# A change to a kernel

A Trainium2 kernel in raw Bass. Each change is traced through the code before it is run; then its result is given, and at the end why.

## The inputs

From the reference program:

~~~python
D_MODEL = 1024
BATCH = 1
SEQ = 256
DEPTH = 1
DEC_BATCH = 1
DEC_SEQ = 512
PAST_LEN = 128
POOL_WINDOWS = (2, 4, 8, 16)
N_POOL_GROUPS = 4
POOL_GROUP_DIM = D_MODEL // 8
POOL_DIM = N_POOL_GROUPS * POOL_GROUP_DIM
N_ATT_HEADS = 8
ATT_HEAD_DIM = D_MODEL // (2 * N_ATT_HEADS)
ATT_V_DIM = 2 * ATT_HEAD_DIM
ATT_DIM = N_ATT_HEADS * ATT_V_DIM
QKV_DIM = 3 * ATT_DIM
IN_DIM = POOL_DIM + QKV_DIM
ROPE_THETA = 10000.0
Q_BLOCK = 128
N_BRANCHES = 2
PEER_HEADS = 8
PEER_KEYS = 128
PEER_EXPERTS = PEER_KEYS * PEER_KEYS
PEER_TOPK = 16
PEER_KEY_DIM = 128
PEER_HALF = PEER_KEY_DIM // 2
TOKEN_CHUNK = 128
NORM_EPS = 1e-6
kernel_name = "hybrid_pool_diffattn_peer_encoder"
_drawn_inputs = setup_inputs
def setup_inputs(seed: int = 0) -> dict:
    key = jax.random.key(seed)
    ks = jax.random.split(key, 32)
    f32 = jnp.float32
    nrm = lambda k, shape, s: jax.random.normal(k, shape, dtype=f32) * s
    L, D = DEPTH, D_MODEL
    return {
        "x_prompt": nrm(ks[0], (BATCH, SEQ, D), 1.0),
        "x_sample": nrm(ks[1], (DEC_BATCH, DEC_SEQ, D), 1.0),
        "c_prompt": nrm(ks[2], (BATCH, D), 1.0),
        "c_sample": nrm(ks[3], (DEC_BATCH, D), 1.0),
        "w_ada": nrm(ks[4], (L, D, 6 * D), D ** -0.5),
        "b_ada": nrm(ks[5], (L, 6 * D), 0.02),
        "g_norm1": 1.0 + nrm(ks[6], (L, D), 0.02),
        "w_in": nrm(ks[7], (L, D, IN_DIM), D ** -0.5),
        "pool_w": nrm(ks[8], (L, N_POOL_GROUPS, POOL_GROUP_DIM, POOL_GROUP_DIM), POOL_GROUP_DIM ** -0.5),
        "pool_scale": 1.0 + nrm(ks[9], (L, POOL_DIM), 0.1),
        "w_pool_out": nrm(ks[10], (L, POOL_DIM, D), POOL_DIM ** -0.5),
        "lam_q1": nrm(ks[11], (L, ATT_HEAD_DIM), 0.1),
        "lam_k1": nrm(ks[12], (L, ATT_HEAD_DIM), 0.1),
        "lam_q2": nrm(ks[13], (L, ATT_HEAD_DIM), 0.1),
        "lam_k2": nrm(ks[14], (L, ATT_HEAD_DIM), 0.1),
        "g_sub": 1.0 + nrm(ks[15], (L, ATT_V_DIM), 0.02),
        "w_att_out": nrm(ks[16], (L, ATT_DIM, D), ATT_DIM ** -0.5),
        "w_gate": nrm(ks[17], (L, D, N_BRANCHES * D), D ** -0.5),
        "b_gate": nrm(ks[18], (L, N_BRANCHES * D), 0.02),
        "w_out": nrm(ks[19], (L, D, D), D ** -0.5),
        "g_norm2": 1.0 + nrm(ks[20], (L, D), 0.02),
        "w_peer_q": nrm(ks[21], (L, D, PEER_HEADS * PEER_KEY_DIM), D ** -0.5),
        "peer_keys": nrm(ks[22], (L, PEER_HEADS, 2, PEER_KEYS, PEER_HALF), PEER_HALF ** -0.5),
        "peer_u": nrm(ks[23], (L, PEER_EXPERTS, D), D ** -0.5),
        "peer_v": nrm(ks[24], (L, PEER_EXPERTS, D), PEER_HEADS ** -0.5),
        "g_final": 1.0 + nrm(ks[25], (D,), 0.02),
    }
def setup_inputs(seed=0):
    import zlib
    import numpy as np
    out = dict(_drawn_inputs(seed))
    spreads = {}
    factors = {'g_norm1': 3.728,
     'lam_k1': 3.525,
     'lam_q2': 3.7,
     'lam_k2': 4.762,
     'g_sub': 15.879,
     'b_gate': 7.79,
     'g_norm2': 9.541,
     'g_final': 7.405}
    for name, (base, spread) in spreads.items():
        noise = np.random.default_rng([zlib.crc32(name.encode()), seed]).standard_normal(out[name].shape)
        drawn = base * np.exp(spread * noise) if base else spread * noise
        out[name] = __import__('jax').numpy.asarray(drawn.astype(out[name].dtype))
    for name, factor in factors.items():
        out[name] = (out[name] * factor).astype(out[name].dtype)
    return out
~~~

## The kernel

This version passes the check below. Parts that the changes do not touch are left out, as marked.

~~~python
from contextlib import ExitStack
import numpy as np
import concourse.bass as bass
from concourse import mybir
F32 = mybir.dt.float32
F32R = mybir.dt.float32r
U32 = mybir.dt.uint32
ALU = mybir.AluOpType
ACT = mybir.ActivationFunctionType
AX = mybir.AxisListType
P = 128
D = 1024
KC = D // P
HEADS = 8
HALF = 64
TOPK = 16
SEQS = (256, 512)
# ... lines 18 to 22 left out
LROW = SMAX + 2 * PAD
STAGE = 32
# ... lines 25 to 32 stand in the diff
         (2, 6), (2, 7))
TILE = KC * P
# ... lines 35 to 42 left out
SPLIT_TILES = SPLIT_HEAD[0] * HEADS + 2 * KC
SCORES_AT = (0, 3, 5, 7, 9, 12)
LATE = 4 + 3 * HEADS + 2 * KC
# ... lines 46 to 51 left out
def after(eng, sem, n):
    if isinstance(n, int) and n <= 0:
        return
    eng.wait_ge(sem, n)
def build(nc, consts, params, rope, keys, pool_w, g_final, x_t, weights, c_rows, table, rows_in, outs):
    with ExitStack() as ctx:
        def sb(name, shape, dt=F32):
            return ctx.enter_context(nc.sbuf_tensor(name, shape, dt))
# ... lines 60 to 70 left out
        gate_zero = gate_cells.rearrange("(c p m n) a -> c p m (n a)", c=2 * ZEROS, p=P, n=2 * P)
        act_dram = scratch("act_scratch", P, P, SEQS[1])
        cst = sb("cst", [P, C_N])
# ... lines 74 to 77 left out
        mod = sb("mod", [P, 48, 2])
        scl = sb("scl", [P, 2, 2, KC])
        modsum = sb("modsum", [P, 2, 2])
        small = sb("small", [P, 16])
        gsub = sb("gsub", [P, 1])
        nlam = sb("nlam", [P, 1])
        score_in = sb("score_in", [P, 2, 2, P])
        best, besti, bestf = sb("best", [P, 2, TOPK]), sb("besti", [P, 2, TOPK], U32), sb("bestf", [P, 2, TOPK])
        cand = sb("cand", [P, 2, TOPK, TOPK])
        pair = sb("pair", [P, TOPK])
# ... lines 88 to 93 stand in the diff
        n_hi, n_lo = (n_memory.enter_context(nc.sbuf_tensor(n, [P, KC, SMAX], F32R)) for n in ("n_hi", "n_lo"))
        n_memory.close()
        f_x1b, f_yb = sb("f_x1b", [P, 4, D]), sb("f_yb", [P, 4, D])
# ... lines 97 to 143 left out
        keybd = lay(HEADS, 2 * P)
# ... lines 145 to 147 left out
        x1tok = lay(2, D)
        gt2row = lay(D)
# ... lines 150 to 164 stand in the diff
                             for n in ("hot1", "hot2", "hot2g"))
        hot_memory.close()
        c_hi, c_lo = sb("c_hi", [P, 2, SMAX], F32R), sb("c_lo", [P, 2, SMAX], F32R)
# ... lines 168 to 170 left out
        late = whole(staged[:])[:, 0:5 * D].rearrange("p (x n) -> p x n", x=5)
# ... lines 172 to 184 left out
        scaled, n_rounded, n_split = sem("scaled"), sem("n_rounded"), sem("n_split")
        n_shifted = sem("n_shifted")
        z_rounded, z_split = sem("z_rounded"), sem("z_split")
        h2_rounded, h2_split = sem("h2_rounded"), sem("h2_split")
# ... lines 189 to 201 left out
        x1_turned, x1_copied, x1_stored = sem("x1_turned"), sem("x1_copied"), [sem("x1_stored0"), sem("x1_stored1")]
        keys_in, pq_done, pq_copied, keyed, keyed_copied = (
            sem("keys_in"), sem("pq_done"), sem("pq_copied"), sem("keyed"), sem("keyed_copied"))
        scores_stored = [sem("scores_stored0"), sem("scores_stored1")]
# ... lines 206 to 209 left out
        score_loaded, score_free = [sem("score_loaded%d" % i) for i in range(3)], sem("score_free")
# ... lines 211 to 215 left out
        zero_ready, zeroed = sem("zero_ready"), sem("zeroed")
# ... lines 217 to 219 left out
        raw_in = [sem("raw_in%d" % i) for i in range(4)]
        hi_ready, lo_ready, tile_done = sem("hi_ready"), sem("lo_ready"), sem("tile_done")
# ... lines 222 to 245 left out
        def at_of(s):
            b, n = PAIRS[s // 2]
            return (2 + s % 2, n) if b == 2 else (b, 2 * n + s % 2)
        def scattered_before(s):
# ... lines 250 to 256 stand in the diff
        def slots_of(k):
# ... lines 258 to 284 stand in the diff
            return (4 + 2 * tb) % 8
        zbanks = ((0, 2, 1, 3), (7, 4, 5, 6))
        ubase = [ADA_RING + g * UNITS_GROUP for g in range(2)]
        qbase = [0, HEADS * SEQS[0] // P]
        tbase = [0, SEQS[0] // P]
        @block.sync
        def _(sp):
# ... lines 292 to 294 left out
            def load_tile(K):
                after(sp, lo_ready, K - 3)
                n = K // P
                sp.dma_start(raw[:, K % 4, :], table[K % P, :, n * D:(n + 1) * D]).then_inc(raw_in[K % 4], 16)
# ... lines 299 to 304 left out
            for g, S in enumerate(SEQS):
# ... lines 306 to 311 left out
                if g == 0:
                    sp.dma_start(hbuf[:, :, 0:S], x_t[g]).then_inc(x_landed, 16)
                    for x, home in enumerate((ovar, obuf)):
                        sp.dma_start(home.rearrange("p k n -> p (k n)"), weights[ADA_RING + x]).then_inc(ada_in[x], 16)
                    constants_of(g)
                b = ubase[g]
                def clear(c):
                    sp.dma_start(gate_zero[c + ZEROS], score_in[:, 1].rearrange("p a n -> p (a n)").unsqueeze(1).broadcast_to(
                        (P, 8, 2 * P))).then_inc(zeroed, 16)
# ... lines 321 to 346 left out
                sp.wait_ge(z_done, HEADS * (g + 1))
# ... lines 348 to 351 left out
                for tb in range(S // P):
                    sp.wait_ge(x1_copied, tbase[g] + tb + 1)
                    sp.dma_start(x1_dram[tbase[g] + tb], x1tok[:, tb % 2, :]).then_inc(x1_stored[tb % 2], 16)
                if g + 1 < len(SEQS):
                    sp.wait_ge(x1_copied, tbase[g] + S // P)
                    sp.wait_ge(scaled, 2 * KC)
# ... lines 358 to 361 left out
                for h in range(HEADS):
                    sp.wait_ge(keyed_copied, 8 * g + h + 1)
                    dst = score_dram.rearrange("(t h) p n -> h p t n", h=HEADS)[h, :, tbase[g]:tbase[g] + S // P, :]
                    sp.dma_start(dst, sc[:, h % 2, 0:2 * S].rearrange("p (t n) -> p t n", n=2 * P)
                                 ).then_inc(scores_stored[h % 2], 16)
# ... lines 367 to 372 stand in the diff
                        sp.dma_start(xg_dram[x], xg_row[:, x, :]).then_inc(xg_stored, 16)
                for j in range(2):
# ... lines 375 to 389 stand in the diff
                sp.dma_start(act_dram[k], act_out[:, k % 4, :]).then_inc(act_stored[k % 4], 16)
            def load_gates(i, half):
                after(sp, coef_ready, 4 * i - 4)
# ... lines 393 to 399 left out
            def load_act(i, t):
                after(sp, c_lo_ready, 4 * i + (t - 3))
# ... lines 402 to 415 stand in the diff
                    for half in range(2):
                        sp.wait_ge(gates_stored[half], 16 * STEPS // 16)
                    first_gates(0, gate_early)
                if k == P - 2:
                    for half in range(2):
                        sp.wait_ge(scattered[half], 16 * TOPK * HEADS)
# ... lines 422 to 428 left out
            def step(i, t, half, last=False):
                if not last:
                    K = 4 * i + (P + 4 + t)
                    sp.wait_ge(lo_ready, K - 3)
                    sp.dma_start(raw[:, t, :], table[bass.ds(4 * i + (t + 4), 1), :, D:2 * D].rearrange("a p n -> (a p) n")
                                 ).then_inc(raw_in[t], 16)
# ... lines 435 to 468 left out
        def _(pe):
            mm = nc.tensor.matmul
            pe.wait_ge(consts_in, 32)
            for g, S in enumerate(SEQS):
# ... lines 473 to 542 left out
                def head(h, par_, do_proj, do_att):
# ... lines 544 to 548 left out
                    def scores(j):
                        if j == 0:
                            for x in "qk":
                                after(pe, roped[x], hg)
                        after(pe, expd_ready, q0 + j - two)
                        if two and j and (not isinstance(h, int) or h >= 3):
                            pe.wait_ge(o_var, hg - 2)
                        o = 1 - par_
                        for m in range(2):
                            r = slice(HALF * m, HALF * m + HALF)
                            last = mm(score_bank(j, m), qk[r, o, 0, j * P:(j + 1) * P], qk[r, o, 1, 0:S],
                                      start=True, stop=True)
                        last.then_inc(scored, 1)
# ... lines 562 to 570 left out
                    def project(x, i, bank, free_sem=None, free_n=0, part=(0, 1)):
                        after(pe, free_sem, free_n)
# ... lines 573 to 612 left out
                    else:
                        turn_v()
                        gate_part(0, 0, (0, 4))
                        pe.wait_ge(copied["v"], 8 * g + HEADS)
# ... lines 617 to 637 left out
                    else:
                        mix_groups(2)
                        pe.wait_ge(roped["k"], 8 * g + HEADS)
# ... lines 641 to 724 left out
                pe.wait_ge(x1_copied, tbase[g] + B)
# ... lines 726 to 741 left out
                for h in range(HEADS):
# ... lines 743 to 747 left out
                    if g:
                        late_product(h % 2, KC + h, h2_split).then_inc(pq_done, 1)
                    else:
                        product(h % 2, wtile(u, h % 4), obuf, normed=h == 0).then_inc(pq_done, 1)
                    if g == 0 and h in (3, 5):
                        x = h // 2 - 1
                        pe.wait_ge(gt2_copied, g + 1)
                        after(pe, xg_copied, x)
# ... lines 756 to 761 left out
                key_scores(HEADS - 1)
# ... lines 763 to 767 left out
            def score(k, n):
                pe.wait_ge(lo_ready, k + 1)
# ... lines 770 to 776 stand in the diff
                pe.wait_ge(lo_ready, k + (P + 1))
# ... lines 778 to 782 left out
                last.then_inc(tile_done, 1)
# ... lines 784 to 790 stand in the diff
                pe.wait_ge(sel_copied, taken)
# ... lines 792 to 794 left out
                after(pe, g_copied, s - 1)
# ... lines 796 to 799 left out
            def turn_block(stage):
                pe.wait_ge(sel_ready, stage)
                after(pe, g_copied, 32 * (stage - 1) - 1)
                for x in range(3):
                    last = nc.tensor.transpose(ps[:, 2, x * P:(x + 1) * P],
                                               sel[:, x, 0:P], ident)
# ... lines 806 to 808 left out
            def scores(tiles):
                for k in tiles:
                    score(k, k)
                    if k in TURN_AT:
# ... lines 813 to 832 stand in the diff
                for m in range(6):
# ... lines 834 to 836 left out
            pe.wait_ge(lo_ready, 2 * P)
            pe.wait_ge(c_lo_ready, P)
            for tb in range(4):
                for k in (P - 2, P - 1):
                    last = combine_block(k, tb, False, k == P - 1)
# ... lines 842 to 847 stand in the diff
            for x in range(2):
# ... lines 849 to 851 left out
            for g, S in enumerate(SEQS):
# ... lines 853 to 872 left out
                def shift(n, dst, c):
                    act.wait_ge(scaled, KC * (2 * g + n) + c + 1)
# ... lines 875 to 877 left out
                def split_weights(j, u, i, later=0):
                    act.wait_ge(unit_in[u % 2], 16 * later + 16 * (u // 2 + 1))
                    o = (u % 2) * UNIT + i * TILE
                    nc.scalar.copy(w_hi[:, j, :], ring[:, o:o + TILE]).then_inc(w_hi_ready, 1)
                if g == 0:
                    for c in range(KC):
                        act.wait_ge(scaled, c + 1)
# ... lines 885 to 889 left out
                for c in range(4):
                    act.wait_ge(p_done, 4 * g + c + 1)
                    nc.scalar.copy(pbuf[:, c, PAD:PAD + S], ps[:, c % 2, 0:S]).then_inc(p_copied, 1)
# ... lines 893 to 896 left out
                def root_variance(x):
                    half = ovar[:, x * HEADS // 2:(x + 1) * HEADS // 2, 0:S]
                    act.wait_ge(o_var, 8 * g + (x + 1) * HEADS // 2)
                    A(half, half, ACT.Sqrt).then_inc(o_rstd, 1)
                def load_ada(u, half, home, x):
                    src = weights[bass.ds(u, 1), :, half * UNIT // 2:(half + 1) * UNIT // 2]
                    act.dma_start(home, src.rearrange("a p (k n) -> (a p) k n", k=KC)).then_inc(ada_in[x], 16)
# ... lines 904 to 907 left out
                def head(h, par_, do_proj, do_att):
# ... lines 909 to 928 left out
                    def raw_out(x, i, bank):
                        act.wait_ge(proj[x], hg + 1)
                        if x == "v":
                            after(act, v_turned, hg)
                            nc.scalar.copy(vh[:, 0, 0:S], ps[:, bank, 0:S]).then_inc(vt_copied, 1)
                        else:
                            after(act, roped[x], hg)
                            nc.scalar.copy(qkraw[:, i, 0:S], ps[:, bank, 0:S]).then_inc(copied[x], 1)
# ... lines 937 to 953 left out
                    if do_att:
# ... lines 955 to 961 left out
                        nc.scalar.copy(vh[:, 1, 0:S], ps[:, 7 - 2 * two, 0:S]).then_inc(copied["v"], 1)
# ... lines 963 to 1001 left out
                    if do_att:
# ... lines 1003 to 1008 left out
                        nc.scalar.copy(dst, ps[:, 1, 0:S]).then_inc(o_copied, 1)
# ... lines 1010 to 1026 left out
                def round_z(c):
                    act.wait_ge(z_ready, 8 * g + c + 1)
                    nc.scalar.copy(n_hi[:, c, 0:S], zbuf[:, c, 0:S]).then_inc(z_rounded, 1)
# ... lines 1030 to 1056 left out
                def x1_out(t):
                    act.wait_ge(x1_turned, tbase[g] + t + 1)
                    if t >= 2:
                        act.wait_ge(x1_stored[t % 2], 16 * ((tbase[g] + t) // 2))
                    nc.scalar.copy(x1tok[:, t % 2, :].rearrange("p (a n) -> p a n", a=2),
                                   ps[:, 6:8, :]).then_inc(x1_copied, 1)
                act.wait_ge(var_ready, 2 * g + 2)
                A(rstd[:, 0:S], rstd[:, 0:S], ACT.Sqrt).then_inc(rstd_ready, 1)
                for c in range(KC + g):
# ... lines 1066 to 1069 left out
                    if g and c:
                        act.wait_ge(norm_done, KC * g + c)
                        nc.scalar.copy(n_hi[:, c - 1, 0:S], obuf[:, c - 1, 0:S]).then_inc(h2_rounded, 1)
                act.wait_ge(gt2_done, g + 1)
                nc.scalar.copy(gt2row.rearrange("p (a n) -> p a n", a=2), ps[:, 6:8, :]).then_inc(gt2_copied, 1)
                for h in range(HEADS + 1):
                    if h < HEADS:
                        act.wait_ge(pq_done, 8 * g + h + 1)
                        if h >= 2:
                            act.wait_ge(keyed, 8 * g + h - 1)
# ... lines 1080 to 1085 stand in the diff
                        nc.scalar.copy(xg_row[:, x, :].rearrange("p (a n) -> p a n", a=2), ps[:, 6:8, :]
                                       ).then_inc(xg_copied, 1)
                    if h:
                        m = h - 1
                        act.wait_ge(keyed, 8 * g + h)
                        if m >= 2:
                            act.wait_ge(scores_stored[m % 2], 16 * (4 * g + m // 2))
                        bank = 2 + 2 * (m % 2)
# ... lines 1094 to 1103 stand in the diff
                A(act_out[:, k % 4, :], ps[:, score_bank(k), :], ACT.Gelu).then_inc(gelu_done, 1)
            def split_coef(k, t):
                act.wait_ge(coef_ready, k + 1)
                act.wait_ge(tile_done, k + (P - 1))
                copy(c_hi[:, t % 2, :], act_in[:, t % 4, :]).then_inc(c_hi_ready, 1)
            def spread_hot(s):
                col = 4 * (s % 32)
                after(act, g_done, s - 1)
                for x in range(4):
                    if s < 32:
                        A(hot1[:, s % 2, x, :], iota, ACT.Abs, bias=sel_n[:, 0, col + x:col + x + 1])
                    A(hot2[:, s % 2, x, :], iota, ACT.Abs, bias=sel_n[:, 1, col + x:col + x + 1])
            def scale_hot(s):
                col = 4 * (s % 32)
# ... lines 1118 to 1124 left out
            def copy_gates(s):
                Q, col = s // 8, 4 * (s % 8)
# ... lines 1127 to 1134 left out
            def exp_block(b0, nb, n):
                act.wait_ge(shifted, n)
                v = sel[:, 2, b0 * P:(b0 + nb) * P]
                A(v, v, ACT.Exp).then_inc(exped, 1)
            def take_block(stage):
# ... lines 1140 to 1143 left out
                copy(sel_t[:], turned_)
                A(sel_n[:], turned_, ACT.Copy, scale=-1.0)
                act.drain()
# ... lines 1147 to 1153 stand in the diff
                after(act, row_used, j - 3)
                A(dot[:, t:t + 1], dot[:, t:t + 1], ACT.Gelu)
                act.drain()
# ... lines 1157 to 1164 stand in the diff
                split_tile(k + 2)
# ... lines 1166 to 1172 stand in the diff
                if k - 1 in TURN_AT:
                    take_block(1 + TURN_AT.index(k - 1))
# ... lines 1175 to 1179 left out
                        copy_gates(s - 1)
# ... lines 1181 to 1187 stand in the diff
            gelu(P - 1)
            split_coef(0, 0)
# ... lines 1190 to 1195 left out
            def turn(i, t, last=False):
                if 4 * i + t < P - 2:
                    split_tile(P + 4 * i + t + 2)
# ... lines 1199 to 1225 left out
        def _(dve):
            V = nc.vector
            tt, ts, stt = V.tensor_tensor, V.tensor_scalar, V.scalar_tensor_tensor
            iota16 = iota[:, 0:TOPK]
            square = (P, TOPK, TOPK)
            def flat(t):
                return t.rearrange("p a b -> p (a b)")
            def top16(src, spare_, val, idx):
# ... lines 1234 to 1237 left out
                dve.drain()
                V.max(val[:, 8:16], spare_)
# ... lines 1240 to 1247 stand in the diff
                    dve.drain()
                if part < 2:
                    top16(score_in[:, slot, part, :], cand[:, part].rearrange("p a b -> p (a b)")[:, 0:P], best[:, part, :], besti[:, part, :])
                    if part == 1:
                        dve.drain()
                        V.tensor_copy(bestf[:], besti[:]).then_inc(score_free, 1)
                    dve.drain()
                elif part == 2:
                    tt(cand[:, 0], best[:, 0, :].unsqueeze(2).broadcast_to(square),
                       best[:, 1, :].unsqueeze(1).broadcast_to(square), ALU.add)
                    dve.drain()
                    top16(flat(cand[:, 0]), flat(cand[:, 1]), pair[:], jbest[:])
                    dve.drain()
                    ts(jhalf[:, 0, :], jbest[:], 4, None, ALU.logical_shift_right)
                    ts(jhalf[:, 1, :], jbest[:], TOPK - 1, None, ALU.bitwise_and)
                    dve.drain()
                    V.tensor_copy(jf[:], jhalf[:])
                    dve.drain()
                else:
                    V.tensor_copy(sel[:, 2, bass.ds(col, TOPK)], pair[:])
                    tt(cand[:].rearrange("p x a b -> p (x a) b"),
                       jf[:].rearrange("p x a -> p (x a)").unsqueeze(2).broadcast_to((P, 2 * TOPK, TOPK)),
                       iota16.unsqueeze(1).broadcast_to((P, 2 * TOPK, TOPK)), ALU.is_equal)
                    dve.drain()
                    tt(cand[:], cand[:], bestf[:].unsqueeze(2).broadcast_to((P, 2, TOPK, TOPK)), ALU.mult)
                    dve.drain()
                    V.tensor_reduce(sel[:, 0:2, bass.ds(col, TOPK)], cand[:], AX.X, ALU.add)
                    dve.drain()
# ... lines 1276 to 1344 left out
            for g, S in enumerate(SEQS):
# ... lines 1346 to 1351 left out
                def norm(n, dst):
                    if g or n:
                        dve.wait_ge(sq_summed, nsq + KC * (n + 1))
                        inverse(rstd[:, 0:S], ps[:, 2, 0:S], D).then_inc(var_ready, 1)
                    dve.wait_ge(rstd_ready, 2 * g + n + 1)
                    for d in range(KC + 2 * max(1 - n, g)):
                        if d < KC:
                            stt(out=dst[:, d, 0:S], in0=hbuf[:, d, 0:S], scalar=scl[:, g, n, d:d + 1],
                                in1=rstd[:, 0:S], op0=ALU.mult, op1=ALU.mult).then_inc(scaled, 1)
                        if n == 0 and g and d >= 2:
                            c = d - 2
                            dve.wait_ge(n_rounded, KC * g + c + 1)
                            stt(out=n_lo[:, c, 0:S], in0=hbuf[:, c, 0:S], scalar=mod[:, c, g:g + 1],
                                in1=n_hi[:, c, 0:S].bitcast(F32), op0=ALU.add, op1=ALU.subtract).then_inc(n_split, 1)
                        if n and g and d >= 2:
                            c = d - 2
                            dve.wait_ge(h2_rounded, c + 1)
                            tt(n_lo[:, c, 0:S], obuf[:, c, 0:S], n_hi[:, c, 0:S].bitcast(F32), ALU.subtract
                               ).then_inc(h2_split, 1)
# ... lines 1371 to 1373 left out
                if g == 0:
                    silu(1)
                    for c in range(KC):
                        dve.wait_ge(n_rounded, c + 1)
                        stt(out=n_lo[:, c, 0:S], in0=hbuf[:, c, 0:S], scalar=mod[:, c, 0:1],
                            in1=n_hi[:, c, 0:S].bitcast(F32), op0=ALU.add, op1=ALU.subtract).then_inc(n_split, 1)
# ... lines 1380 to 1384 left out
                def head(h, par_, do_proj, do_att):
# ... lines 1386 to 1408 left out
                    def rope_(x, i):
# ... lines 1410 to 1416 left out
                        tt(dst, dst, rtmp[:, 0:S], ALU.add).then_inc(roped[x], 1)
# ... lines 1418 to 1452 left out
                for h in range(HEADS):
                    if h == HEADS // 2:
                        head_variance(HEADS - 1)
                    if h % (HEADS // 2) == 0:
                        dve.wait_ge(o_rstd, 2 * g + h // (HEADS // 2) + 1)
                    stt(out=obuf[:, h, 0:S], in0=obuf[:, h, 0:S], scalar=gsub[:, 0:1], in1=ovar[:, h, 0:S],
                        op0=ALU.mult, op1=ALU.mult).then_inc(o_normed, 1)
                def branches(c, j):
# ... lines 1461 to 1466 left out
                    tt(z, z, att, ALU.add).then_inc(z_ready, 1)
# ... lines 1468 to 1528 left out
            def coefficient(i, t, half):
# ... lines 1530 to 1532 left out
                tt(c, c, gate_in[:, half, :, t % 4, :], ALU.mult).then_inc(coef_ready, 1)
            def split_coef(k, t):
                dve.wait_ge(c_hi_ready, k + 1)
                tt(c_lo[:, t % 2, :], act_in[:, t % 4, :], c_hi[:, t % 2, :].bitcast(F32),
                   ALU.subtract).then_inc(c_lo_ready, 1)
            def shift_block(b0, nb):
                h = nb * HEADS
                v = sel[:, 2, b0 * P:(b0 + nb) * P].rearrange("p (h k) -> p h k", k=TOPK)
                V.tensor_copy(gsum[:, 0:h], v[:, :, 0])
                dve.drain()
                tt(v, v, gsum[:, 0:h].unsqueeze(2).broadcast_to((P, h, TOPK)), ALU.subtract).then_inc(shifted, 1)
            def norm_block(b0, nb, n, out, done):
                h = nb * HEADS
                v = sel[:, 2, b0 * P:(b0 + nb) * P].rearrange("p (h k) -> p h k", k=TOPK)
# ... lines 1547 to 1549 left out
                V.reciprocal(gsum[:, 0:h], gsum[:, 0:h])
                dve.drain()
# ... lines 1552 to 1559 stand in the diff
                tt(v.rearrange("p (h k) -> p h k", k=TOPK), v.rearrange("p (h k) -> p h k", k=TOPK),
                   gsum[:, 0:2].unsqueeze(2).broadcast_to((P, 2, TOPK)), ALU.subtract).then_inc(pair_shifted, 1)
                for x in range(2):
# ... lines 1563 to 1570 stand in the diff
                V.reciprocal(gsum[:, 2:4], gsum[:, 2:4])
                dve.drain()
                tt(cell_g[:, n:n + 32].rearrange("p (h k) -> p h k", k=TOPK), v,
                   gsum[:, 2:4].unsqueeze(2).broadcast_to((P, 2, TOPK)), ALU.mult).then_inc(pair_ready, 1)
            def row_dot(j, t, x):
                dve.wait_ge(row_in[t], 16 * (j // 4) + 16 if isinstance(j, int) else j)
                V.tensor_tensor_reduce(out=rows[:, t, 0:D], in0=rows[:, t, 0:D], in1=x_tok[:, x, :], scale=1.0, scalar=0.0,
                                       op0=ALU.mult, op1=ALU.add, accum_out=dot[:, t:t + 1]).then_inc(dotted, 1)
            def row_add(j, t, x, opens=False):
                dve.wait_ge(cf_ready, j + 1)
                if opens:
                    ts(g_acc[:, x, :], rows[:, t, D:2 * D], cf[:, t:t + 1], None, ALU.mult).then_inc(row_used, 1)
                else:
                    stt(out=g_acc[:, x, :], in0=rows[:, t, D:2 * D], scalar=cf[:, t:t + 1], in1=g_acc[:, x, :],
                        op0=ALU.mult, op1=ALU.add).then_inc(row_used, 1)
# ... lines 1586 to 1603 stand in the diff
                        hot_keys(s)
                lower_tile(k + 2)
                for j in slots_of(k):
# ... lines 1607 to 1613 stand in the diff
                m, parts = search_of(k)
                b, h = at_of(m)
# ... lines 1616 to 1622 stand in the diff
                    shift_block(0, 1)
            dve.wait_ge(gate_early, 16)
# ... lines 1625 to 1628 left out
            def invert(x):
                dve.wait_ge(y_squared, x + 1)
                inverse(var[:, x:x + 1], sums[:, x:x + 1], D).then_inc(y_var, 1)
# ... lines 1632 to 1634 left out
            def finish_gathered(x):
# ... lines 1636 to 1640 left out
                tt(y, y, f_x1a[:, x, :], ALU.add).then_inc(y_ready, 1)
            def turn(i, t, half, last=False):
# ... lines 1643 to 1651 left out
                if not (last and t >= 2):
# ... lines 1653 to 1660 left out
                    tt(c, c, gate_in[:, 1 - half if over else half, :, (t + 2) % 4, :], ALU.mult).then_inc(coef_ready, 1)
# ... lines 1662 to 1676 left out
            def merge(j):
# ... lines 1678 to 1682 left out
                tt(y, y, f_x1b[:, j, :], ALU.add).then_inc(y_ready, 1)
# ... lines 1684 to 1698 left out
        def _(pool):
            G = nc.gpsimd
            G.memset(score_in[:, 1], 0.0).then_inc(zero_ready, 1)
            for g, S in enumerate(SEQS):
# ... lines 1703 to 1708 left out
                def window(c, w):
# ... lines 1710 to 1726 left out
                    G.tensor_tensor(pdif[:, c, 0:S], mean, pbuf[:, c, PAD:PAD + S], ALU.subtract).then_inc(pool_diff, 1)
# ... lines 1728 to 1760 left out
            def gather(j):
                after(pool, row_used, j - 3)
                G.indirect_dma_start(rows[:, j % 4, :], None, rows_in,
                                     bass.IndirectOffsetOnAxis(ap=pick_e[:, j:j + 1], axis=0)
                                     ).then_inc(row_in[j % 4], 16)
            def scatter(n):
                b, h = n // TOPK % 2, n // (2 * TOPK)
                if n % (2 * TOPK) == 0:
                    pool.wait_ge(pair_ready, h + 1)
                if n % TOPK == 0:
                    after(pool, scattered[b], 16 * TOPK * h)
# ... lines 1772 to 1776 left out
            sent = 0
            for k in range(2 * P):
# ... lines 1779 to 1786 stand in the diff
                    pace -= 1
            assert sent == 2 * P
# ... lines 1789 to 1866 left out
~~~

## The check

Each version is built for the chip and then run in the instruction-level simulator with its race detector on. The run must end, and the outputs must be finite and agree with the reference within bounds. A version can fail by a data race, a semaphore race, a deadlock, NaN or inf, wrong values, a read of memory that it has not written, or a refusal by the build. The simulator fills memory that was never written with NaN and refuses most reads of bytes that still belong to an earlier tile.

## Change 1, to the kernel above

~~~diff
--- before.py
+++ after.py
@@ -25,8 +25,9 @@
 QUARTERS = SEQS[1] // STAGE
 STEPS = 2 * P // 4
 SLOTS = 2 * P
-DENSE = 24
-TURN_AT = (25, 89)
+DENSE = 20
+TURN_AT = (21, 85)
+IN_TRUNK = 2
 ZEROS = 16
 AHEAD = 2
 PAIRS = ((2, 0), (0, 0), (0, 1), (2, 1), (0, 2), (0, 3), (2, 2), (1, 0), (2, 3), (1, 1), (2, 4), (1, 2), (2, 5), (1, 3),
@@ -88,6 +89,7 @@
         jbest, jhalf, jf = sb("jbest", [P, TOPK], U32), sb("jhalf", [P, 2, TOPK], U32), sb("jf", [P, 2, TOPK])
         sel = sb("sel", [P, 3, 2 * P])
         gsum = sb("gsum", [P, 16])
+        sel_s = sb("sel_s", [P, 3, 64])
         pick_e, pick_g = sb("pick_e", [P, SLOTS], U32), sb("pick_g", [P, SLOTS])
         fin = sb("fin", [P, 16])
         n_memory = ExitStack()
@@ -150,15 +152,15 @@
         diag = lay(KC, P)
         xg_row = lay(2, D)
         trunk_memory.close()
-        t_hi, t_lo = sb("t_hi", [P, 3, D], F32R), sb("t_lo", [P, 3, D], F32R)
+        rows = sb("rows", [P, 4, 2 * D])
+        raw = sb("raw", [P, 4, D])
+        t_ab, t_c = sb("t_ab", [P, 2, 2, D], F32R), sb("t_c", [P, 1, 2, D], F32R)
         act_in = sb("act_in", [P, 4, SMAX])
-        raw = sb("raw", [P, 4, D])
         gate_in = sb("gate_in", [P, 2, QUARTERS, 4, STAGE])
         act_out = gate_in[:, 1].rearrange("p q t n -> p (q t n)").rearrange("p (a n) -> p a n", a=4)
         staged = sb("staged", [P, 2, P, STAGE])
         sel_t, sel_n = sb("sel_t", [P, 3, P]), sb("sel_n", [P, 3, P])
         cell, cell_g = sb("cell", [P, 2 * P], U32), sb("cell_g", [P, 2 * P])
-        rows = sb("rows", [P, 4, 2 * D])
         x_tok, g_acc = sb("x_tok", [P, 2, D]), sb("g_acc", [P, 2, D])
         hot_memory = ExitStack()
         hot1, hot2, hot2g = (hot_memory.enter_context(nc.sbuf_tensor(n, [P, 2, 4, P], F32))
@@ -250,7 +252,7 @@
             return sum(b == 2 for b, _ in PAIRS[:s // 2])
         def load_scores(eng, early, s):
             after(eng, score_free, s if early else s + 15)
-            u, slot = (s, 0) if early else (16 + HEADS * at_of(s)[0] + at_of(s)[1], s % 2)
+            u, slot = (s, 0) if early else (16 + HEADS * at_of(s)[0] + at_of(s)[1], (s + 1) % 2)
             eng.dma_start(score_in[:, slot].rearrange("p a n -> p (a n)"),
                           score_dram[bass.ds(u, 1)].rearrange("a p n -> (a p) n")
                           ).then_inc(score_loaded[0 if early else 1 + slot], 16)
@@ -258,27 +260,32 @@
             if k < DENSE:
                 return ()
             if k < P:
-                j = k - DENSE + min(max(k - 105, 0) // 2, 8)
-                return (j, j + 1) if k % 2 == 0 and 106 <= k <= 120 else (j,)
+                j = k - DENSE + min(max(k - 101, 0) // 2, 8)
+                return (j, j + 1) if k % 2 == 0 and 102 <= k <= 116 else (j,)
             v = k - P
             if v >= P - 4:
                 return ()
-            j = P - DENSE + 8 + v + min((v + 2) // 6, 20)
-            return (j, j + 1) if v % 6 == 3 and v < 120 else (j,)
+            j = P - DENSE + 8 + v + min((v + 3) // 7, 16)
+            return (j, j + 1) if v % 7 == 4 and v < 112 else (j,)
         def starts(s):
-            return 2 * s if s < DENSE // 2 else DENSE + 4 * (s - DENSE // 2)
+            return 2 * (s - IN_TRUNK) if s < IN_TRUNK + DENSE // 2 else DENSE + 4 * (s - IN_TRUNK - DENSE // 2)
         def search_of(k):
             if k < DENSE:
-                return k // 2, (0, 1) if k % 2 == 0 else (2, 3)
-            s = DENSE // 2 + (k - DENSE) // 4
+                return IN_TRUNK + k // 2, (0, 1) if k % 2 == 0 else (2, 3)
+            s = IN_TRUNK + DENSE // 2 + (k - DENSE) // 4
             return (s, ((k - DENSE) % 4,)) if s < 2 * len(PAIRS) else (0, ())
         def pair_of(k):
+            if k < 0:
+                return 0
             s, parts = search_of(k)
             return scattered_before(s) if 3 in parts and s % 2 and PAIRS[s // 2][0] == 2 else None
         def steps_of(k):
-            if k < 26 or k > 121 or (k < 90 and k % 2):
+            if k < 22 or k > 117 or (k < 86 and k % 2):
                 return ()
-            return ((k - 26) // 2,) if k < 90 else (k - 58,)
+            return ((k - 22) // 2,) if k < 86 else (k - 54,)
+        def tile_parts(K):
+            home = t_c[:, 0] if K % 3 == 2 else t_ab[:, K % 3]
+            return home[:, 0, :], home[:, 1, :]
         def score_bank(k):
             return (6, 7, 0, 1)[k % 4]
         def bank_of(tb):
@@ -367,6 +374,17 @@
                     if g + 1 < len(SEQS) and h % 4 == 3:
                         sp.wait_ge(pq_done, 8 * g + h + 1)
                         load_unit(weights[UNITS_ADA + h // 4], (ubase[g + 1] + h // 4) % 2)
+                    if g and h == 1:
+                        sp.wait_ge(scaled, 4 * KC)
+                        sp.wait_ge(x1_copied, tbase[g] + S // P)
+                        for k in range(4):
+                            load_tile(k)
+                    if g and h == 3:
+                        sp.wait_ge(zeroed, 16 * ZEROS)
+                        sp.wait_ge(scores_stored[0], 16 * 5)
+                        load_scores(sp, False, 0)
+                        sp.wait_ge(score_free, 16)
+                        load_scores(sp, False, 1)
                     if g == 0 and h in (4, 6):
                         x = h // 2 - 2
                         sp.wait_ge(xg_copied, x + 1)
@@ -375,15 +393,8 @@
                     sp.wait_ge(x1_stored[j], 16 * (tbase[g] + S // P) // 2)
                     sp.wait_ge(scores_stored[j], 64 * (g + 1))
                 sp.wait_ge(gt2_stored, 16 * (g + 1))
-                if g:
-                    sp.wait_ge(zeroed, 16 * ZEROS)
                 if g == 0:
                     sp.wait_ge(xg_stored, 32)
-                else:
-                    sp.wait_ge(scaled, 4 * KC)
-                    sp.wait_ge(x1_copied, tbase[g] + S // P)
-                    for k in range(4):
-                        load_tile(k)
             all_done(sp)
             def store_act(k):
                 sp.wait_ge(gelu_done, k + 1)
@@ -402,14 +413,13 @@
                 after(sp, act_stored[t], 16 * i + 16)
                 sp.dma_start(act_in[:, t, :], act_dram[bass.ds(4 * i + t, 1)].rearrange("a p n -> (a p) n")
                              ).then_inc(act_loaded[t], 16)
-            for x in range(2):
-                load_scores(sp, False, x)
+            load_scores(sp, False, 2)
             for x in range(2):
                 sp.dma_start(x_tok[:, x, :], xg_dram[x]).then_inc(x_in, 16)
             for k in range(P):
                 i, t = k // 4, k % 4
                 load_tile(k + 4)
-                for x in range(2, 2 * len(PAIRS)):
+                for x in range(3, 2 * len(PAIRS)):
                     if starts(x - 1) == k:
                         load_scores(sp, False, x)
                 if k == P - 3:
@@ -770,7 +780,7 @@
                 after(pe, gelu_done, k - 3)
                 pairs = []
                 for c in range(KC):
-                    uh, ul = t_hi[:, n % 3, c * P:(c + 1) * P], t_lo[:, n % 3, c * P:(c + 1) * P]
+                    uh, ul = (x[:, c * P:(c + 1) * P] for x in tile_parts(n))
                     pairs += [(uh, n_hi[:, c, :]), (uh, n_lo[:, c, :]), (ul, n_hi[:, c, :])]
                 products(ps[:, score_bank(n), :], pairs, True, True).then_inc(tile_done, 1)
             def combine(k, t, start=False):
@@ -784,7 +794,7 @@
             def combine_block(t, tb, start, stop):
                 ch, cl = (x[:, t % 2, tb * P:(tb + 1) * P] for x in (c_hi, c_lo))
                 for f in range(2):
-                    vh_, vl = (x[:, (P + t) % 3, f * 512:(f + 1) * 512] for x in (t_hi, t_lo))
+                    vh_, vl = (x[:, f * 512:(f + 1) * 512] for x in tile_parts(P + t))
                     last = products(ps[:, bank_of(tb) + f, :], [(ch, vh_), (ch, vl), (cl, vh_)], start, stop)
                 return last
             def gate_step(s, parity, taken):
@@ -813,20 +823,18 @@
                         turn_block(1 + TURN_AT.index(k))
                     for s in steps_of(k):
                         gate_step(s, s % 2, 1 + s // 32)
-            scores(range(12))
-            scores(range(12, 24))
-            scores(range(24, 28))
+            scores(range(24))
             with pe.Fori(0, 5) as i:
                 for m in range(12):
-                    score(12 * i + (28 + m), 28 + m)
+                    score(12 * i + (24 + m), 24 + m)
                     if m % 2 == 0:
                         gate_step(6 * i + (1 + m // 2), (1 + m // 2) % 2, 1)
-            scores(range(88, 98))
+            scores(range(84, 94))
             with pe.Fori(0, 2) as i:
                 for m in range(12):
-                    score(12 * i + (98 + m), 98 + m)
+                    score(12 * i + (94 + m), 94 + m)
                     gate_step(12 * i + (40 + m), m % 2, 2)
-            scores(range(122, P))
+            scores(range(118, P))
             for t in range(4):
                 combine(t, t, start=t == 0)
             with pe.Fori(0, 20) as i:
@@ -842,6 +850,12 @@
                 last.then_inc(last_done, 1)
         @block.scalar
         def _(act):
+            def split_tile(K):
+                if K < 2:
+                    act.wait_ge(h2_split, KC)
+                act.wait_ge(raw_in[K % 4], 16 * (K // 4) + 16)
+                after(act, tile_done, K - 2)
+                nc.scalar.copy(tile_parts(K)[0], raw[:, K % 4, :]).then_inc(hi_ready, 1)
             A = nc.scalar.activation
             act.wait_ge(consts_in, 32)
             act.wait_ge(c_in, 16)
@@ -1080,6 +1094,8 @@
                         nc.scalar.copy(qh[:, h % 2, 0:S], ps[:, h % 2, 0:S]).then_inc(pq_copied, 1)
                         if g and h < HEADS - 3:
                             late_weights(KC + 3 + h)
+                        if g and h >= HEADS - 2:
+                            split_tile(h - (HEADS - 2))
                     if g == 0 and h in (4, 6):
                         x = h // 2 - 2
                         act.wait_ge(xg_turned, x + 1)
@@ -1094,10 +1110,6 @@
                         nc.scalar.copy(sc[:, m % 2, 0:2 * S].rearrange("p (a n) -> p a n", n=512),
                                        ps[:, bank:bank + S // 256, :]).then_inc(keyed_copied, 1)
             copy = nc.scalar.copy
-            def split_tile(K):
-                act.wait_ge(raw_in[K % 4], 16 * (K // 4) + 16)
-                after(act, tile_done, K - 2)
-                copy(t_hi[:, K % 3, :], raw[:, K % 4, :]).then_inc(hi_ready, 1)
             def gelu(k):
                 act.wait_ge(tile_done, k + 1)
                 after(act, act_stored[k % 4], 16 * (k // 4))
@@ -1147,7 +1159,7 @@
                 act.sem_inc(sel_copied, 1)
             def exp_pair(p):
                 act.wait_ge(pair_shifted, p + 1)
-                v = sel[:, 2, P + 32 * (p % 2):P + 32 * (p % 2) + 32]
+                v = sel_s[:, 2, 32 * (p % 2):32 * (p % 2) + 32]
                 A(v, v, ACT.Exp).then_inc(pair_exped, 1)
             def gathered(j, t):
                 act.wait_ge(dotted, j + 1)
@@ -1157,8 +1169,6 @@
                 A(cf[:, t:t + 1], dot[:, t:t + 1], ACT.Copy, scale=pick_g[:, bass.ds(j, 1)]).then_inc(cf_ready, 1)
             exp_block(0, 2, 1)
             all_done(act)
-            split_tile(0)
-            split_tile(1)
             for k in range(P):
                 if k:
                     gelu(k - 1)
@@ -1166,7 +1176,7 @@
                 for j in slots_of(k)[:1]:
                     if j:
                         gathered(j - 1, (j - 1) % 4)
-                if k > 1 and pair_of(k - 2) is not None:
+                if k > 0 and pair_of(k - 2) is not None:
                     exp_pair(pair_of(k - 2))
                 if k + 1 in TURN_AT:
                     exp_block(0, 1, 2 + TURN_AT.index(k + 1))
@@ -1181,7 +1191,7 @@
                 for s in steps_of(k + 1):
                     if 0 < s < 32:
                         spread_hot(s)
-                if k == P - 6:
+                if k == P - 10:
                     copy_gates(STEPS - 1)
                 for j in slots_of(k)[1:]:
                     gathered(j - 1, (j - 1) % 4)
@@ -1240,8 +1250,8 @@
                 dve.drain()
                 V.max_index(idx[:, 8:16], val[:, 8:16], spare_)
                 return last
-            def search(early, s, col, part):
-                slot = 0 if early else s % 2
+            def search(early, s, col, part, sel=sel):
+                slot = 0 if early else (s + 1) % 2
                 if part == 0:
                     dve.wait_ge(score_loaded[0 if early else 1 + slot], 16 * s + 16 if early else 16 * (s // 2) + 16)
                     V.tensor_copy(jf[:, 0, 0:1], score_in[:, slot, 0, 0:1])
@@ -1552,8 +1562,8 @@
                 tt(out.rearrange("p (h k) -> p h k", k=TOPK), v, gsum[:, 0:h].unsqueeze(2).broadcast_to((P, h, TOPK)),
                    ALU.mult).then_inc(done, 1)
             def place_pair(p):
-                o, n = P + 32 * (p % 2), 32 * p
-                keys1, keys2, v = (sel[:, x, o:o + 32] for x in range(3))
+                o, n = 32 * (p % 2), 32 * p
+                keys1, keys2, v = (sel_s[:, x, o:o + 32] for x in range(3))
                 stt(out=keys1, in0=keys1, scalar=float(P), in1=keys2, op0=ALU.mult, op1=ALU.add)
                 V.tensor_copy(gsum[:, 0:2], v.rearrange("p (h k) -> p h k", k=TOPK)[:, :, 0])
                 dve.drain()
@@ -1563,8 +1573,8 @@
                     ts(cell[:, n + TOPK * x:n + TOPK * (x + 1)], keys1[:, TOPK * x:TOPK * (x + 1)], float(STAGE),
                        token[:, x:x + 1], ALU.mult, ALU.add)
             def weigh_pair(p):
-                o, n = P + 32 * (p % 2), 32 * p
-                v = sel[:, 2, o:o + 32].rearrange("p (h k) -> p h k", k=TOPK)
+                o, n = 32 * (p % 2), 32 * p
+                v = sel_s[:, 2, o:o + 32].rearrange("p (h k) -> p h k", k=TOPK)
                 dve.wait_ge(pair_exped, p + 1)
                 V.tensor_reduce(gsum[:, 2:4], v, AX.X, ALU.add)
                 dve.drain()
@@ -1586,18 +1596,28 @@
             stt(out=pick_e[:], in0=sel[:, 0, :], scalar=float(P), in1=sel[:, 1, :], op0=ALU.mult, op1=ALU.add
                 ).then_inc(expert_ready, 1)
             shift_block(0, 2)
+            def late_search(m, part):
+                b, h = at_of(m)
+                if b >= 2:
+                    search(False, m, 16 * (2 * (scattered_before(m) % 2) + b - 2), part, sel_s)
+                else:
+                    search(False, m, 16 * h, part)
+            def lower_tile(K):
+                dve.wait_ge(hi_ready, K + 1)
+                tt(tile_parts(K)[1], raw[:, K % 4, :], tile_parts(K)[0].bitcast(F32), ALU.subtract).then_inc(lo_ready, 1)
+            for m in range(IN_TRUNK):
+                for part in range(4):
+                    late_search(m, part)
+            lower_tile(0)
+            lower_tile(1)
             norm_block(0, 2, 1, pick_g[:], picked)
             all_done(dve)
+            place_pair(0)
             def use_slot(j):
                 row_dot(j, j % 4, j // P)
                 if j:
                     dve.drain()
                     row_add(j - 1, (j - 1) % 4, (j - 1) // P, opens=(j - 1) % P == 0)
-            def lower_tile(K):
-                dve.wait_ge(hi_ready, K + 1)
-                tt(t_lo[:, K % 3, :], raw[:, K % 4, :], t_hi[:, K % 3, :].bitcast(F32), ALU.subtract).then_inc(lo_ready, 1)
-            lower_tile(0)
-            lower_tile(1)
             for k in range(P):
                 for s in steps_of(k):
                     if s >= 32:
@@ -1607,7 +1627,7 @@
                     if j == 0:
                         dve.wait_ge(x_in, 32)
                     use_slot(j)
-                if k > 1 and pair_of(k - 2) is not None:
+                if k > 0 and pair_of(k - 2) is not None:
                     weigh_pair(pair_of(k - 2))
                 if k + 1 in TURN_AT:
                     norm_block(0, 1, 2 + TURN_AT.index(k + 1), sel[:, 2, 0:P], sel_ready)
@@ -1616,7 +1636,7 @@
                 for part in parts:
                     if (b, h, part) == (1, 0, 3):
                         dve.wait_ge(sel_turned, 1)
-                    search(False, m, P + 16 * (2 * (scattered_before(m) % 2) + b - 2) if b >= 2 else 16 * h, part)
+                    late_search(m, part)
                 if pair_of(k) is not None:
                     place_pair(pair_of(k))
                 if k + 2 in TURN_AT:
@@ -1779,8 +1799,8 @@
                 for j in slots_of(k):
                     if j + AHEAD < SLOTS:
                         gather(j + AHEAD)
-                known = 2 * TOPK * sum(pair_of(x) is not None for x in range(min(k - 1, P)))
-                pace = 3 if k < DENSE or (k >= 96 and k % 2 == 0) else 2
+                known = 2 * TOPK * sum(pair_of(x) is not None for x in range(-1, min(k - 1, P)))
+                pace = 3 if k < DENSE or (k >= 92 and k % 2 == 0) else 2
                 while sent < known and (pace > 0 or k == P - 1):
                     scatter(sent)
                     sent += 1
~~~

### Trace

1. Hunks in order.
- Constants: `DENSE` 24 to 20, `TURN_AT` (21, 85), `IN_TRUNK = 2`.
- New `sel_s` [P,3,64], 768 bytes per partition.
- Overlay after `trunk_memory.close()`: `rows`, `raw`, `t_ab`, `t_c`, `act_in`.
- `load_scores` slot becomes `(s + 1) % 2`; `slots_of`, `starts`, `search_of`, `pair_of`, `steps_of` are rescaled; `tile_parts` is new.
- SP: tile loads 0 to 3 move to g=1 h=1, score loads 0 and 1 to h=3, and the `zeroed` wait moves with them.
- PE: operands through `tile_parts`, loop bounds 4 lower.
- ACT: `split_tile` 0 and 1 move into h = 6, 7; `exp_pair` uses `sel_s`.
- DVE: two late searches and `lower_tile` 0, 1 come before `all_done`; `place_pair(0)` comes after it.
- Pool: `known` and `pace`.

2. Overlay sizes. Before: t_hi, t_lo 24 KiB, act_in 8, so raw sits at 32 to 48; gate_in 48 to 64, staged 64 to 96, selections and cells 5, rows 32. After: rows 0 to 32, raw again 32 to 48, t_ab 48 to 64, t_c 64 to 72, act_in 72 to 80, gate_in 80 to 96, staged 96 to 128. The sum is unchanged.

3. Is raw safe at h=1 while trunk buffers live? Its offset is the old one, and the waits `scaled, 4 * KC` and `x1_copied, tbase[g] + S // P` travel with it. The waits dropped from in front of it are `scores_stored`, `gt2_stored` and `zeroed`, which concern other buffers if raw lies over `hbuf`. The trunk layout is left out.

4. t_ab is written at h = 6 under `act.wait_ge(h2_split, KC)`. `h2_split` follows the last printed read of `obuf`: `tt(n_lo[:, c, 0:S], obuf[:, c, 0:S], ...)`. For g=1, PE uses `late_product`, not `obuf`. The wait fits an overlay on `obuf`; t_c is first written at K=2, after `all_done`.

5. Does moving `staged` hurt? `late = whole(staged[:])[:, 0:5 * D]` moves from 64..84 KiB to 96..116 KiB. Its new underlay is among the omitted lines. No printed line shows a conflict, and none rules one out.

6. Scores in trunk. Search 0 is (b,n)=(2,0): u = 16+16+0 = 32; search 1: u = 40. Both are head 0 of the g=1 token blocks 4 and 5. SP waits `scores_stored[0]` for 80: four g=0 stores make 64, head 0 makes 80. Could head 2's increments meet that wait? ACT copies m=2 only after `scores_stored[0]` reaches 16*(4+1)=80, and SP issues head 2 after that copy, so head 0 has landed in full.

7. Slot 1 is the zero source of `clear`; load 0 writes slot 1 after `zeroed` reaches 16*ZEROS. The h loop is printed from `keyed_copied` on and holds no further clear. Slot 0 belongs to early searches; load 1 waits `score_free` 16, the count after early search 15. Search 2 (slot 1) needs 17, search 3 (slot 0) needs 18, and `score_loaded` values are 16, 16, then 32 for s=2. These agree with `16 * (s // 2) + 16`.

8. Could SP at h=3 deadlock on `score_free` 16? DVE's `pick_e` comes straight after the helper definitions, so the early searches lie in the trunk loop, ahead of the late ones. Their loads are in omitted lines. The printed text shows no load of an early score after h=3.

9. `sel_s`. ACT's `exp_block(0, 2, 1)` works on all of `sel[:, 2]` while searches 0 and 1 run. Those have b = 2, 3, so `late_search` sends them to `sel_s` columns 0 and 16; there is no overlap. Part 3 ends with a drain before `place_pair(0)`. Columns written by search 12 at k=23 reuse half 0, weighed at k=1. `cell`, an overlay, is written only after `all_done(dve)`.

10. Pair timing. `k > 0 and pair_of(k - 2)` gives pair 0 at k=1 on both ACT and DVE. The next is s=7 at k=11, p=1, weighed at 13. The last is s=31 at k=99, weighed at 101. Pool's `range(-1, min(k - 1, P))` first counts pair 0 at k=1; eight pairs give 256 = 2P. From k=101 about 44 remain at 2.5 a trip, so they finish near 119, before P-2.

11. Turns. Block 0 uses searches 2 to 5 and 8 to 11; 11 ends at k=19, where `shift_block` follows. Block 1 ends with s=27 at k=83, again its shift trip. Search 14 part 3 at k=31 keeps the `sel_turned` wait. `gsum` is consumed within each block helper before the next writer.

12. Steps. k=22 gives 0, 84 gives 31, 86 gives 32, 117 gives 63. PE: `scores(range(24))` includes turn 21 and step 0. The first loop covers 24..83 with steps 1..30. Then come 84..93, and 94..117 with 40..63. Strides of 12 keep bank mod 4 and tile mod 3. `copy_gates(STEPS - 1)` at 118 follows step 63 at 117.

13. Slots. k=20 gives 0; 102 gives 82, 83; 103 gives 84; 116 gives 103, 104; 117 gives 105; 127 gives 115. v=0 gives 116; v=4 gives 120, 121; v=5 gives 122; v=109 is the 16th double; v=123 gives 116+123+16=255. Every slot occurs once.

14. `tile_parts(K)` takes Python integers: `raw_in[K % 4]` already needed them, and PE passes `n`. Each part is [P, D] F32R, as before. Semaphores `hi_ready` and `lo_ready` still count 1, 2, 3; `load_tile(4)` waits for 1. SP post-barrier starts at x=2, then x=3 at k=0 (`starts(2)` = 0), so no load is doubled or missed.

15. Rows move to 0..32 KiB. Pool's first gathers and their barrier are in omitted lines, and no printed line shows them early.

16. Weighing: schedules, counters and slots close by number. The riskiest new accesses are the in-trunk writes of t_ab, closed as far as printed by `act.wait_ge(h2_split, KC)`, and the moved `late` view, whose underlay is not printed. A fault, if any, would be a data race there. The forecast is a pass.

Verdict before the run: it passes the check (chance of passing: 66 in 100).

### Result

The version deadlocked.

~~~text
DeadlockException: Deadlock detected!
simulate(): machine quiescent with 45 timeline(s) still parked — deadlock:
  core 0 I-15297: parked on SemWait { wait: SyncWait { sync_type: semaphore, id: 236, ant_name: Some("cf_ready"), wait_mode: sem_ge_imm, wait_value: Some(121), wait_reg: None }, receive_overhead_ns: 7 }
  core 0 I-18487: parked on SemWait { wait: SyncWait { sync_type: semaphore, id: 237, ant_name: Some("row_used"), wait_mode: sem_ge_imm, wait_value: Some(120), wait_reg: None }, receive_overhead_ns: 8 }
  core 0 I-6074: parked on SemWait { wait: SyncWait { sync_type: semaphore, id: 228, ant_name: Some("c_lo_ready"), wait_mode: sem_ge_reg, wait_value: None, wait_reg: Some("PE_tmp_6071") }, receive_overhead_ns: 29 }
[cut]
~~~

## Trying a fix

The cut message shows DVE waiting for `cf_ready` 121 in `row_add(120)` and, likely Pool, `row_used` 120 in `gather(123)`. Step 13 is wrong: in `slots_of`, v=3 gives 119, but `min((v + 3) // 7, 16)` is already 1 at v=4, giving 121 and 122. Slot 120 never occurs; v=5 repeats 122. Following `use_slot(119)`, `use_slot(121)` skips `row_add(119)`, so `row_used` stays 119. ACT's calls skip `gathered(119)`, so `cf_ready` ends at 120. Pool skips `gather(122)` and waits at 123. PE's `c_lo_ready` wait likely follows. The repair must raise the offset one trip after each double slot, as the old `(v + 2) // 6` did after `v % 6 == 3`. All engines share `slots_of`; its k < P branch steps correctly.

~~~diff
--- before.py
+++ after.py
@@ -266,5 +266,5 @@
             if v >= P - 4:
                 return ()
-            j = P - DENSE + 8 + v + min((v + 3) // 7, 16)
+            j = P - DENSE + 8 + v + min((v + 2) // 7, 16)
             return (j, j + 1) if v % 7 == 4 and v < 112 else (j,)
         def starts(s):
~~~

Now v=4 gives 120 and 121, v=5 gives 122, v=11 gives 128 and 129, v=109 gives 240 and 241, v=110 gives 242 and v=123 gives 255, so every slot occurs once and both counters climb without a gap. No memory moves. The remaining risk is the left-out second-half loops, which may assume the old period of six, and a race that the deadlock hid. The run got past the trunk, so a pass is more likely than not. Chance of passing: 77 in 100.

The patched version passed the check.

The run confirms the numbering: the patched version ends and passes, though it was not run on a chip. The patch cures the fault with no added wait and gives up no part of the change. The second-half calls on ACT and DVE stand in left-out lines; that they take their slots from `slots_of` is inferred from the messages and from the patch, which changes that formula alone. "All engines share `slots_of`" is too wide: its printed uses are on ACT, DVE and Pool.

## Why change 1 failed

The rule comes from the code: every slot index must occur once, in order, because `row_add(j)` waits for a count that holds only if each earlier slot added its one. Before the change, the offset rose one trip after each doubled trip. A chip would be harmed too: the counts cannot be reached, and the Trainium skill's page on debugging hangs names an unsatisfiable set of waits as a cause of hangs (not run).

The trace in hindsight. Step 13 went wrong: "v=4 gives 120, 121" and "Every slot occurs once". The offset was taken to rise after the doubled trip, and the printed formula was not evaluated there. The same slip occurs at all 16 doubled trips: v = 109 gives (241, 242), and v = 110 gives 242 again. The end value 255 at v = 123 is right all the same: the early rise falsifies only the doubled trips themselves.

Step 16's "schedules, counters and slots close by number" repeated the false result, and its preferred risk, a data race on the in-trunk writes of `t_ab` or on the moved `late` view, was not what failed. The patched version keeps those overlays and passes. The pace count in step 10 holds on recount. Step 3 left `x1_stored` out of the waits dropped from in front of the tile loads; the omission played no part in this failure.

To carry over. When a slot formula with doubled trips changes its period, evaluate it on the doubled trip and its two neighbours: the offset must rise only after the doubled trip, and a correct last index does not show that none was skipped or repeated.
